# A change to a kernel

A Trainium2 kernel in raw Bass. Each change is traced through the code before it is run; then its result is given, and at the end why.

## The inputs

From the reference program:

~~~python
D_MODEL = 2048
BATCH = 1
SEQ = 256
DEPTH = 1
D_RNN = 2048
RNN_BLOCKS = 16
RNN_BLOCK_W = D_RNN // RNN_BLOCKS
CONV_W = 4
LRU_C = 8.0
HEAD_DIM = 128
HEADS_PER_GROUP = 8
DILATED_GROUPS = ((128, 1), (512, 4), (2048, 16))
N_GROUPS = len(DILATED_GROUPS)
N_ATTN_HEADS = N_GROUPS * HEADS_PER_GROUP
D_QKV = N_ATTN_HEADS * HEAD_DIM
D_ATTN_OUT = HEADS_PER_GROUP * HEAD_DIM
ATTN_BLOCK = 128
ROPE_THETA = 500000.0
ROT_DIM = HEAD_DIM // 4
NORM_EPS = 1e-6
SPLIT_SIZES = (D_RNN, D_RNN, D_QKV, D_QKV, D_QKV, D_ATTN_OUT, D_MODEL, D_MODEL)
D_IN_TOTAL = 2 * D_RNN + 3 * D_QKV + D_ATTN_OUT + 2 * D_MODEL
DEPTH_2 = 2
CTX_LEN = 256
GRID_W = 64
D_MIX = D_MODEL
ATT_WIDTH = D_MIX // 2
POOL_WIDTH = D_MIX // 4
CONV_WIDTH = D_MIX - ATT_WIDTH - POOL_WIDTH
ATT_HEADS = 8
ATT_HD = ATT_WIDTH // (2 * ATT_HEADS)
ATT_VD = 2 * ATT_HD
POOL_WINDOWS = (2, 4, 8, 16)
POOL_GROUPS = len(POOL_WINDOWS)
POOL_GD = POOL_WIDTH // POOL_GROUPS
CONV_K = 31
Q_BLOCK = 128
EPS = 1e-6
def setup_inputs(seed=0):
    out = dict(first_inputs(seed))
    for name, value in second_inputs(seed + 1).items():
        if name != "x":
            out[name + "_2"] = value
    return out
def setup_inputs(seed=0):
    import zlib
    import numpy as np
    out = dict(_drawn_inputs(seed))
    spreads = {}
    factors = {'b_rg': 8.0,
     'b_ig': 8.0,
     'ln_post_g': 3.881,
     'b_mod_2': 4.352,
     'norm_g_2': 5.092,
     'lambda_q1_2': 6.335,
     'lambda_k1_2': 6.06,
     'lambda_q2_2': 7.448,
     'lambda_k2_2': 64.0,
     'subln_g_2': 23.649,
     'pool_scale_2': 8.0,
     'b_dw_2': 34.087,
     'conv_ln_g_2': 32.185,
     'conv_ln_b_2': 64.0}
    for name, (base, spread) in spreads.items():
        noise = np.random.default_rng([zlib.crc32(name.encode()), seed]).standard_normal(out[name].shape)
        drawn = base * np.exp(spread * noise) if base else spread * noise
        out[name] = jnp.asarray(drawn.astype(out[name].dtype))
    for name, factor in factors.items():
        out[name] = (out[name] * factor).astype(out[name].dtype)
    return out
~~~

## The kernel

This version passes the check below. Parts that the changes do not touch are left out, as marked.

~~~python
from collections import namedtuple
from contextlib import ExitStack
import math
import concourse.bass as bass
from concourse import mybir
F32 = mybir.dt.float32
F32R = mybir.dt.float32r
ALU = mybir.AluOpType
ACT = mybir.ActivationFunctionType
AX = mybir.AxisListType
ds = bass.ds
P = 128
T = 256
NT = T // P
D = 2048
KT = D // P
CH = 512
EPS = 1e-6
D_RNN = 2048
HG = 8
# ... lines 21 to 35 left out
NCH = D // CH
# ... lines 37 to 41 left out
HP = H2 // 2
# ... lines 43 to 50 left out
SCALE2 = float(D // 2 // (2 * H2)) ** -0.5
STRAIGHT = 4
# ... lines 53 to 136 left out
        first = AT[h][2 * x.values * t]
# ... lines 138 to 155 left out
class Chain:
    def __init__(self, sem):
        self.sem, self.base, self.n = sem, 0, 0
    def link(self, ins):
        ins.then_inc(self.sem, 1)
        self.n += 1
        return self.base + self.n
    def wait(self, eng, value=None):
        eng.wait_ge(self.sem, self.base + self.n if value is None else value)
    def enter(self, step, per):
        self.first = self.base + self.n
# ... lines 167 to 171 left out
def build_program(nc, t, out):
    with ExitStack() as ctx:
        KB = 1024
        base = nc.sbuf_base + (-nc.sbuf_base) % 64
        def at(name, off, shape, dt=F32):
            return nc.alloc_sbuf_tensor_at(name, shape, dt, offset=base + off)
# ... lines 178 to 199 left out
        o_hi = at("o_hi", regO, [P, HG, T], F32R)
        o_lo = at("o_lo", regO + 8 * KB, [P, HG, T], F32R)
# ... lines 202 to 252 left out
        sm = at("sm", cm + 4096, [P, 64])
# ... lines 254 to 276 left out
        vc = at("vc", regO + 8 * KB, [P, NT, H2 * P])
        H = KB // 2
# ... lines 279 to 288 left out
        qkT2 = at("qkT2", rt + 57 * H, [P, 2, CH])
        prb = at("prb", rt + 65 * H, [P, 4, CH])
        prb_r = turned_view("prb", rt + 65 * H, [P, 4, CH])
        aT = at("aT", rt + 81 * H, [P, 8, P])
        o2s = at("o2s", rt + 89 * H, [P, 2, NT, P])
        rtmp2 = at("rtmp2", rt + 93 * H, [P, NT, CH])
        kcs = at("kcs", rt + 101 * H, [P, 2, T])
# ... lines 296 to 334 left out
        X = [ctx.enter_context(nc.psum_tensor(f"aux{a}", [P, CH], F32)) for a in range(4)]
        LNPRE, CONVW, CONVB, BRG, BIG = 0, 16, 80, 96, 112
# ... lines 337 to 345 left out
        roped, qkT_ps, qkT_sb, scores_ps, masked, negmax, probs = (
            sem(n) for n in ("roped", "qkT_ps", "qkT_sb", "scores_ps", "masked", "negmax", "probs"))
        pT_ps, pT_sb, pv_ps, og_ready, oT_ps, oT_hi, oT_lo = (
# ... lines 349 to 361 left out
            def at(self, name, value):
                use = self.use - (name == "roped")
                return self.sems[name], self.totals[name] * use + value
# ... lines 365 to 376 left out
        WHOLE = dict(
# ... lines 378 to 381 left out
            aT_ps=H2, aT_sb=2 * H2, pv_ps=H2, o_sb=H2, sq=2 * H2, ms=HP, sd=HP, og=4 * HP, oT_ps=HP, o_hi=HP, o_lo=HP,
# ... lines 383 to 509 left out
        def _(sp):
# ... lines 511 to 513 left out
            def tokens(m):
# ... lines 515 to 658 left out
                def link(ins):
                    nonlocal n
                    ins.then_inc(S["win"], 1)
                    n += 1
                    pool.wait_ge(*S.at("win", n))
# ... lines 664 to 685 left out
                        pool.tensor_copy(kcs[:, :, :], kc[:, 2 * p:2 * p + 2, :]).then_inc(S["keys_r"], 4)
# ... lines 687 to 749 left out
        def _(pe):
            def turn(dst, src):
                return pe.transpose(dst.bitcast(F32R), src, ident[:, :])
# ... lines 753 to 771 left out
            def scores(p, g):
                for h in range(2):
                    pe.wait_ge(qkT_sb, 6 * p + 2 * g + h + 1)
                    x = X[h]
                    pe.matmul(x[:, 0:P], qkT[:, h, 0:P], qkT[:, h, 2 * P:3 * P], start=True, stop=True)
                    pe.matmul(x[:, P:3 * P], qkT[:, h, P:2 * P], qkT[:, h, 2 * P:4 * P],
                              start=True, stop=True).then_inc(scores_ps, 1)
# ... lines 779 to 789 left out
            def pv(p, h):
                pe.wait_ge(pT_sb, 2 * p + h + 1)
                if h == 0:
                    pe.wait_ge(masked, 6 * p + 6)
                else:
                    pe.wait_ge(og_ready, 2 * p + 1)
                hs = slice(h * P, (h + 1) * P)
                o = X[2][:, P:2 * P]
                for g in range(NG):
                    pe.matmul(o, pT[:, 3 * g], vt[:, g, 0, hs], start=g == 0, stop=g == NG - 1)
                o = X[2][:, 2 * P:3 * P]
                for g in range(NG):
                    pe.matmul(o, pT[:, 3 * g + 1], vt[:, g, 0, hs], start=g == 0, stop=False)
                    last = pe.matmul(o, pT[:, 3 * g + 2], vt[:, g, 1, hs], start=False, stop=g == NG - 1)
                last.then_inc(pv_ps, 1)
            def t_o(p):
                pe.wait_ge(og_ready, 2 * p + 2)
                pe.wait_ge(pT_sb, 2 * p + 2)
                for h in range(2):
                    for m in range(NT):
                        last = turn(X[2][:, (2 * h + m) * P:(2 * h + m + 1) * P], og_r[:, m, h, :])
                last.then_inc(oT_ps, 1)
# ... lines 812 to 973 left out
            def context_keys(s):
                S = ST[s]
                q = QA(s)
                for c in range(4):
                    if c >= 2:
                        pe.wait_ge(*S.at("ev_act", c - 1))
                        pe.wait_ge(*S.at("ev_dve", c - 1))
                    else:
                        pair_free(s, c)
                    for g in range(8):
# ... lines 984 to 987 left out
                        if c in (1, 2) and g == 4:
                            pe.wait_ge(*S.at("ev_act", c))
                            pe.wait_ge(*S.at("ev_dve", c))
# ... lines 991 to 993 left out
            def stream(s):
# ... lines 995 to 999 left out
                def t_qk(p, first):
                    if rotary:
                        pe.wait_ge(*S.at("roped", 8 * (p + 1)))
                    else:
                        pe.wait_ge(*S.at("ev_dve", STRAIGHT + 2 * p + 1))
                        pe.wait_ge(*S.at("ev_act", STRAIGHT + 2 * p + 1))
                    for h in range(2):
# ... lines 1007 to 1013 stand in the diff
                                last = turn(X[h][:, (2 * j + m) * P:(2 * j + m + 1) * P], qk2_r[:, m, (2 * j + h) * P:(2 * j + h + 1) * P])
                        last.then_inc(S["qkT_ps"], 1)
                def scores(p, h):
                    if h == 0:
                        pe.wait_ge(*S.at("qkT_sb", 4 * p + 4))
                        pe.wait_ge(*S.at("keys_r", 4 * p + 4))
                        pe.wait_ge(*S.at("o_sb", 2 * p))
                    else:
                        pe.wait_ge(*S.at("aT_sb", 4 * p + 2))
                        pe.wait_ge(*S.at("o_hi", p))
                        pe.wait_ge(*S.at("o_lo", p))
# ... lines 1025 to 1040 stand in the diff
                        pe.wait_ge(*S.at("o_sb", 2 * p))
                    for m in range(NT):
                        for k in range(nk):
                            last = turn(X[m + h][:, k * P:(k + 1) * P], prb_r[:, m, k * P:(k + 1) * P])
                    last.then_inc(S["aT_ps"], 1)
                def pv(p, h):
                    pe.wait_ge(*S.at("aT_sb", 4 * p + 2 * h + 2))
                    if h == 0:
                        pe.wait_ge(*S.at("prob", 8 * p + 8))
                    else:
                        pe.wait_ge(*S.at("o_sb", 2 * p + 1))
                    pe.wait_ge(*S.at("ev_act", STRAIGHT + 2 * p + 2))
                    pe.wait_ge(*S.at("ev_dve", STRAIGHT + 2 * p + 2))
                    for m in range(NT):
                        for k in range(nk):
                            own = s != 0 and k < 2
                            v = vg[:, k, h * P:(h + 1) * P] if own else vc[:, k % 2, ds(256 * p + P * h, P)]
                            last = pe.matmul(X[3][:, (2 * h + m) * P:(2 * h + m + 1) * P], aT[:, 4 * m + k], v,
                                             start=k == 0, stop=k == nk - 1)
                    last.then_inc(S["pv_ps"], 1)
                def t_o(p):
                    pe.wait_ge(*S.at("og", 4 * p + 4))
                    for h in range(2):
                        for m in range(NT):
                            last = turn(X[2][:, (2 * h + m) * P:(2 * h + m + 1) * P], og2_r[:, h, m])
                    last.then_inc(S["oT_ps"], 1)
                q = QA(s)
                for n in range(32):
                    mod_visit(q + n)
                    if n == 20:
                        pe.wait_ge(*S.at("ev_dve", 2))
                        eight(0, stg_r, 0).then_inc(S["uT_ps"], 1)
                    if n == 28:
                        pe.wait_ge(*S.at("ev_dve", 3))
                        pe.wait_ge(*S.at("ev_act", 3))
# ... lines 1076 to 1078 left out
                    if g == 0 and c >= 2:
                        pe.wait_ge(*S.at("ev_act", c - 1))
                        pe.wait_ge(*S.at("ev_dve", c - 1))
                    elif g == 0:
                        pair_free(s, c)
                    products(pe, q, n, (c + flip) % 2, 2 * g, a_hi, a_lo, g == 0, g == 7)
                def iteration(p, level):
                    q = QP(s, p)
                    for n in range(SGP):
                        mod_visit(q + n)
                        if level == 0:
                            if n == 8:
                                pe.wait_ge(*S.at("ev_dve", 4))
                                pe.wait_ge(*S.at("up_r", 2))
                                eight(0, stg2_r, 0).then_inc(S["gpT_ps"], 1)
                                pe.wait_ge(*S.at("win", 12))
                                pe.wait_ge(*S.at("pool_in", 32))
                                pe.wait_ge(*S.at("up_r", 2))
                                if s:
                                    pe.wait_ge(mod_chunk, len(SUMS) - (s == 1))
                                for g in range(4):
# ... lines 1100 to 1106 stand in the diff
                                pe.wait_ge(*S.at("prob", 8 * (p - 1) + 4))
                                t_o(p - 2)
                            if n == 7:
                                scores(p - 1, 1)
                            if n == 12:
                                t_probs(p - 1, 1)
# ... lines 1113 to 1122 stand in the diff
                            pe.wait_ge(*S.at("ev_dve", STRAIGHT + 2 * p + (c - 1)))
                        products(pe, q, n, (c + flip) % 2, 2 * g, a_hi, a_lo, g == 0, g == 7)
                iteration(0, 0)
                iteration(1, 1)
                for p in range(2, HP):
                    iteration(p, 2)
                q, p = QT(s), HP - 1
# ... lines 1130 to 1136 stand in the diff
                        pe.wait_ge(*S.at("ev_act", EV))
                        pe.wait_ge(*S.at("ev_dve", EV))
                        for m in range(NT):
# ... lines 1140 to 1161 stand in the diff
                            tokens = slice(m * P, (m + 1) * P)
                            for k in range(4):
                                pe.matmul(X[m][:, :], c_hi[:, k, tokens], wpw_hi[region][:, k], start=k == 0, stop=False)
                                pe.matmul(X[m][:, :], c_lo[:, k, tokens], wpw_hi[region][:, k], start=False, stop=False)
                                last = pe.matmul(X[m][:, :], c_hi[:, k, tokens], wpw_lo[region][:, k], start=False, stop=k == 3)
                        last.then_inc(S["pw_ps"], 1)
                        t_o(p)
# ... lines 1169 to 1176 left out
                    if n < 8:
                        if n == 0:
                            pe.wait_ge(*S.at("ev_act", EV - 1))
                            pe.wait_ge(*S.at("ev_dve", EV - 1))
                        products(pe, q, n, flip, 2 * n, a_hi, a_lo, n == 0, n == 7)
                        continue
                    c, j = OUT_ORDER[n - 8]
                    if j == 0:
# ... lines 1185 to 1187 left out
                        elif c == 1:
                            pe.wait_ge(*S.at("ev_act", EV + 1))
                            pe.wait_ge(*S.at("ev_dve", EV + 1))
                        else:
                            pe.wait_ge(*S.at("res", 2 * NT * (c - 2) + NT))
                    if j in (2, 3):
                        pe.wait_ge(*S.at("o_hi", j + 1))
# ... lines 1195 to 1210 left out
        def _(act):
# ... lines 1212 to 1255 left out
            def softmax_exp(p):
                for h in range(2):
# ... lines 1258 to 1260 left out
                    act.activation(v0, v0, ACT.Exp, bias=small[:, 8 + 2 * h:9 + 2 * h],
                                   accum_out=small[:, 12 + 2 * h:13 + 2 * h]).then_inc(probs, 1)
                    act.activation(v1, v1, ACT.Exp, bias=small[:, 9 + 2 * h:10 + 2 * h],
                                   accum_out=small[:, 13 + 2 * h:14 + 2 * h]).then_inc(probs, 1)
# ... lines 1265 to 1279 left out
            def gate_sigmoids(p, rest):
                act.wait_ge(gates_ps, 2 * p + 1 + rest)
                for kind, j in [(1, 2), (1, 3)] if rest else [(0, 0), (0, 1), (0, 2), (0, 3), (1, 0), (1, 1)]:
                    bank = X[j // 2] if kind == 0 else X[2 - j // 2 * 2]
                    act.activation((ra, ib)[kind][:, j], bank[:, (j % 2) * T:(j % 2 + 1) * T], ACT.Sigmoid,
                                   bias=cols_a[:, ds((BRG, BIG)[kind] + 4 * p + j, 1)]).then_inc(gates_sb, 1)
# ... lines 1286 to 1412 left out
            def context_keys(s):
                S = ST[s]
                q = QA(s)
                for n in range(32):
# ... lines 1417 to 1426 left out
                    if n in (15, 23):
# ... lines 1428 to 1431 left out
                        for j in range(2):
                            act.activation(kc[:, 4 * c + 2 * j:4 * c + 2 * j + 2, :], pair_of(X[j], 0), ACT.Copy).then_inc(S["kT_sb"], 1)
                    if n == 27:
                        act.wait_ge(split_used, STR_SG[s] + 24)
                        act.wait_ge(mod_rows, rows_after(11, 4))
                        act.activation(vc[:, 1, 0:CH], acc[0][1][:, :], ACT.Copy).then_inc(S["ev_act"], 1)
            def stream(s):
# ... lines 1439 to 1444 left out
                def qkT_copy(p):
                    for h in range(2):
                        act.wait_ge(*S.at("qkT_ps", 2 * p + h + 1))
                        act.wait_ge(*S.at("sc_ps", 2 * p))
                        if s == 1 and p == 0 and h == 0:
                            act.wait_ge(mod_rows, OPS_BEFORE[11])
                        if s:
                            act.activation(kq_hi[h][:, 0:2 * T], X[h][:, :], ACT.Copy).then_inc(S["qkT_sb"], 1)
                            continue
                        if p == 0 and h == 0:
                            act.wait_ge(mod_rows, rows_after(9, 2))
                        act.activation(qkT2[:, h, 0:T], X[h][:, 0:T], ACT.Copy).then_inc(S["qkT_sb"], 1)
                        dst = kc[:, ds(2 * p + h, 1), :].rearrange("p a c -> p (a c)")
                        act.activation(dst, X[h][:, T:2 * T], ACT.Copy).then_inc(S["qkT_sb"], 1)
                    if s:
                        act.wait_ge(*(ST[0].at("qkT_sb", 2 * H2) if s == 1 else ST[2].at("kT_sb", 4)))
                        for h in range(2):
                            act.activation(kq_hi[h][:, 2 * T:], kc[:, 2 * p + h, :], ACT.Copy).then_inc(S["qkT_sb"], 1)
                def exps(p, h):
                    act.wait_ge(*S.at("nmax", 2 * p + h + 1))
                    act.wait_ge(*S.at("aT_ps", 2 * p + h))
# ... lines 1466 to 1471 stand in the diff
                    for m in range(NT):
                        act.activation(aT[:, 4 * m:4 * m + nk], X[m + h][:, 0:nk * P].rearrange("p (b c) -> p b c", b=nk),
                                       ACT.Copy).then_inc(S["aT_sb"], 1)
                def squares(p):
                    act.wait_ge(*S.at("o_sb", 2 * p + 2))
                    for h in range(2):
                        for m in range(NT):
                            act.activation(og2[:, h, m], o2s[:, h, m], ACT.Square,
                                           accum_out=sm[:, 24 + 2 * h + m:25 + 2 * h + m]).then_inc(S["sq"], 1)
                def roots(p):
                    act.wait_ge(*S.at("ms", p + 1))
                    act.activation(sm[:, 32:36], sm[:, 28:32], ACT.Sqrt).then_inc(S["sd"], 1)
                def o_high(p):
# ... lines 1485 to 1487 left out
                    act.activation(b_hi[:, ds(2 * p, 2), :], pair_of(X[2], 0), ACT.Copy).then_inc(S["o_hi"], 1)
                def vg_read(p, last):
                    act.wait_ge(split_used, HEAD_SG[s] + 16 + SGP * p)
                    act.wait_ge(*S.at("og", 4 * p))
                    act.wait_ge(*S.at("pv_ps", 2 * p))
                    for m in range(NT):
                        act.activation(vg[:, m, 256:512], pair[1][m][:, 256:512], ACT.Sigmoid).then_inc(S["vsig"], 1)
                    dst = vc[:, 1, ds(256 * p, 256)] if s == 0 else vg[:, 1, 0:256]
                    act.activation(dst, pair[1][1][:, 0:256], ACT.Copy).then_inc(S["ev_act"], 1)
                q = QA(s)
                for n in range(32):
                    hi(act, q, n)
                    if s == 0 and n == 3:
                        act.wait_ge(split_used, STR_SG[0])
                        act.activation(y_tc[:, 1, CH * (NCH - 1):], acc[1][1][:, :], ACT.Copy).then_inc(y_act, 1)
# ... lines 1503 to 1522 left out
                    if n == 18:
# ... lines 1524 to 1527 left out
                        act.activation(stg2[:, 1], pair[1][1][:, :], ACT.Sigmoid).then_inc(S["ev_act"], 1)
                    if n == 24:
                        act.wait_ge(*S.at("uT_ps", 1))
                        for j in range(2):
                            act.activation(upad[:, 2 * j:2 * j + 2, PADW:PADW + T], pair_of(X[j], 0), ACT.Copy).then_inc(S["upad_r"], 1)
                    if n == 26:
                        done(3)
                        act.activation(stg[:, 1], pair[0][1][:, :], ACT.Copy).then_inc(S["ev_act"], 1)
                    if n == 31:
                        act.wait_ge(*S.at("upT_ps", 1))
                        for j in range(2):
                            act.activation(upl[:, 2 * j:2 * j + 2, PADW:PADW + T], pair_of(X[j], 0), ACT.Copy).then_inc(S["up_r"], 1)
                def iteration(p, level):
                    q = QP(s, p)
                    for n in range(SGP):
                        hi(act, q, n)
                        if level == 0:
                            if n == 2:
                                done(4)
                                act.activation(stg2[:, 0], pair[1][0][:, :], ACT.Sigmoid)
                                act.activation(stg2[:, 1], pair[1][1][:, :], ACT.Sigmoid).then_inc(S["ev_act"], 1)
                            if n == 10:
                                act.wait_ge(*S.at("gpT_ps", 1))
                                for j in range(2):
                                    act.activation(gp[:, 2 * j:2 * j + 2, :], pair_of(X[j], 0), ACT.Copy).then_inc(S["gp_r"], 1)
                            if n == 13:
                                act.wait_ge(*S.at("yp", 4))
                                act.activation(b_hi[:, 8:12, :], win_a[:, :, 0:T], ACT.Copy).then_inc(S["yp_hi"], 1)
                        if level >= 1:
                            if level >= 2 and n == 1:
                                roots(p - 2)
# ... lines 1559 to 1572 stand in the diff
                            act.wait_ge(*S.at("qkT_ps", 2 * p))
                            act.activation(qk2[:, 1], pair[0][1][:, :], ACT.Copy).then_inc(S["ev_act"], 1)
                        if n == 15:
                            qkT_copy(p)
                            if level >= 1:
                                squares(p - 1)
# ... lines 1579 to 1581 left out
                    iteration(p, 2)
                q, p = QT(s), HP - 1
                for n in range(TAIL):
                    hi(act, q, n)
                    if n == 0:
                        roots(p - 1)
# ... lines 1588 to 1602 stand in the diff
                            act.activation(cT[:, 2 * j:2 * j + 2, :], pair_of(pair[1][j], 0), ACT.Copy).then_inc(S["cT_sb"], 1)
                        act.wait_ge(*S.at("cT_sb", 2))
                        for j in range(4):
                            g, b = LNG + 4 * l + j, LNB + 4 * l + j
                            i = act.activation(lnsig[:, j], cT[:, j], ACT.Sigmoid, scale=cols_b[:, g:g + 1], bias=cols_b[:, b:b + 1])
                        i.then_inc(S["conv_act"], 1)
                    if n == 10:
                        act.wait_ge(split_used, TAIL_SG[s] + 8)
                        act.activation(stg[:, 0], pair[0][0][:, :], ACT.Sigmoid)
                        act.activation(stg[:, 1], pair[0][1][:, :], ACT.Sigmoid).then_inc(S["ev_act"], 1)
                    if n == 11:
                        aT_copy(p, 1)
                    if n == 12:
                        act.wait_ge(*S.at("ln_y", 1))
                        act.activation(c_hi[:, :, :], cT[:, :, :], ACT.Copy).then_inc(S["conv_act"], 1)
                        act.wait_ge(*S.at("pw_in", 64))
                        for j in range(2):
                            act.activation(wpw_hi[region][:, 2 * j:2 * j + 2, :], wpw[region][:, 2 * j:2 * j + 2, :],
                                           ACT.Copy).then_inc(S["conv_act"], 1)
# ... lines 1622 to 1627 left out
                    if n == 19:
# ... lines 1629 to 1631 left out
                        elif s == 1:
                            act.wait_ge(gate_out, 16 * 10)
                        for j in range(2):
                            act.activation(b_hi[:, 12 + 2 * j:14 + 2 * j, :], pair_of(X[j], 0), ACT.Copy).then_inc(S["yc_hi"], 1)
# ... lines 1636 to 1641 left out
            def final_squares(c):
                act.wait_ge(*ST[3].at("res", 2 * NT * (c + 1)))
                cs = slice(CH * c, CH * (c + 1))
                for m in range(NT):
                    i = 24 + NT * c + m
                    act.activation(squares_out[1][:, m, cs], xo[:, m, cs], ACT.Square,
                                   accum_out=small[:, i:i + 1]).then_inc(ss_ready, 1)
# ... lines 1649 to 1668 left out
        def _(dve):
# ... lines 1670 to 1765 left out
            def row_max(p):
                dve.wait_ge(masked, 6 * p + 6)
                for h in range(2):
                    step.link(dve.tensor_reduce(small[:, 8 + 2 * h:9 + 2 * h], s_sb[:, h, :, 0:P], AX.XY, ALU.max, negate=True))
                    dve.tensor_reduce(small[:, 9 + 2 * h:10 + 2 * h], s_sb[:, h, :, P:3 * P], AX.XY, ALU.max,
                                      negate=True).then_inc(negmax, 1)
# ... lines 1772 to 2076 left out
                        dve.tensor_copy(stg[:, 0], acc[c % 2][0][:, :]).then_inc(S["ev_dve"], 1)
                    if n == 27:
                        dve.wait_ge(split_used, STR_SG[s] + 24)
                        dve.tensor_copy(vc[:, 0, 0:CH], acc[0][0][:, :]).then_inc(S["ev_dve"], 1)
            def stream(s, last_stage_end):
# ... lines 2082 to 2087 left out
                def rope(p):
                    dve.wait_ge(tables_in, 16 * 9)
                    dve.wait_ge(*S.at("ev_act", STRAIGHT + 2 * p + 1))
                    dve.wait_ge(*S.at("ev_dve", STRAIGHT + 2 * p + 1))
# ... lines 2092 to 2094 left out
                    step.wait(dve)
                    step.link(dve.tensor_tensor(v, v, cos, ALU.mult))
                    step.wait(dve)
                    half = lambda x, i: x[:, :, :].rearrange("p m (b c) -> p (m b) c", c=32)[:, :, 16 * i:16 * i + 16]
                    dve.tensor_tensor(half(qk2, 0), half(qk2, 0), half(rtmp2, 1), ALU.subtract).then_inc(S["roped"], 4)
                    dve.tensor_tensor(half(qk2, 1), half(qk2, 1), half(rtmp2, 0), ALU.add).then_inc(S["roped"], 4)
                def qk_low(p):
                    if p == 0:
                        dve.wait_ge(*S.at("gpT_ps", 1))
                    for h in range(2):
                        dve.wait_ge(*S.at("qkT_sb", 4 * p + h + 1))
                        dve.wait_ge(*S.at("sc_ps", 2 * p))
                        dve.tensor_tensor(kq_lo[h][:, 0:2 * T], X[h][:, :], kq_hi[h][:, 0:2 * T].bitcast(F32),
                                          ALU.subtract).then_inc(S["keys_r"], 1)
                def maxima(p, h):
                    dve.wait_ge(*S.at("sc_ps", 2 * p + h + 1))
                    for b in range(4):
                        step.link(dve.tensor_reduce(sm[:, 8 + b:9 + b], X[b][:, 0:nk * P], AX.X, ALU.max, negate=True))
                    step.wait(dve)
                    dve.tensor_scalar(sm[:, 12:16], sm[:, 8:12], SCALE2, None, ALU.mult).then_inc(S["nmax"], 1)
                def mix(p, h):
                    dve.wait_ge(*S.at("prob", 8 * p + 4 * h + 4))
                    step.link(dve.reciprocal(sm[:, 22:24], sm[:, 18:20]))
                    step.link(dve.scalar_tensor_tensor(out=sm[:, 52 + 2 * h:54 + 2 * h], in0=sm[:, 16:18], scalar=EPS, in1=sm[:, 16:18],
                                                       op0=ALU.mult, op1=ALU.mult))
                    step.wait(dve)
                    step.link(dve.scalar_tensor_tensor(out=sm[:, 22:24], in0=sm[:, 22:24], scalar=sm[:, 4:5], in1=sm[:, 16:18],
                                                       op0=ALU.mult, op1=ALU.mult))
                    step.wait(dve)
# ... lines 2124 to 2129 stand in the diff
                def means(p):
                    dve.wait_ge(*S.at("sq", 4 * p + 4))
                    dve.scalar_tensor_tensor(out=sm[:, 28:32], in0=sm[:, 24:28], scalar=1.0 / P, in1=sm[:, 52:56],
                                             op0=ALU.mult, op1=ALU.add).then_inc(S["ms"], 1)
                def gate_o(p):
                    dve.wait_ge(*S.at("sd", p + 1))
                    step.link(dve.reciprocal(sm[:, 36:40], sm[:, 32:36]))
                    step.wait(dve)
                    for h in range(2):
                        for m in range(NT):
                            dve.scalar_tensor_tensor(out=og2[:, h, m], in0=o2s[:, h, m], scalar=sm[:, 36 + 2 * h + m:37 + 2 * h + m],
                                                     in1=vg[:, m, 256 + P * h:256 + P * (h + 1)], op0=ALU.mult, op1=ALU.mult).then_inc(S["og"], 1)
                def o_low(p):
                    dve.wait_ge(*S.at("o_hi", p + 1))
                    k = ds(2 * p, 2)
                    dve.tensor_tensor(b_lo[:, k, :], pair_of(X[2]), b_hi[:, k, :].bitcast(F32), ALU.subtract).then_inc(S["o_lo"], 1)
                def vg_read(p):
                    dve.wait_ge(*S.at("vsig", 2 * p + 2))
                    dve.wait_ge(*S.at("ev_act", STRAIGHT + 2 * p + 2))
                    for m in range(NT):
                        step.link(dve.tensor_tensor(vg[:, m, 256:512], vg[:, m, 256:512], pair[1][m][:, 256:512], ALU.mult))
                    dst = vc[:, 0, ds(256 * p, 256)] if s == 0 else vg[:, 0, 0:256]
                    step.link(dve.tensor_copy(dst, pair[1][0][:, 0:256]))
                    step.wait(dve)
# ... lines 2154 to 2158 left out
                    i.then_inc(S["ev_dve"], 1)
# ... lines 2160 to 2178 left out
                for n in range(32):
# ... lines 2180 to 2189 left out
                        dve.tensor_copy(vc[:, 0, CH:2 * CH], acc[1][0][:, :]).then_inc(ST[2]["ev_dve"], 1)
# ... lines 2191 to 2194 left out
                        dve.tensor_copy(stg[:, 0], pair[0][0][:, :]).then_inc(S["ev_dve"], 1)
                    if n == 19:
                        dve.wait_ge(*S.at("ev_act", 2))
                        dve.wait_ge(*S.at("ev_dve", 1))
                        dve.tensor_tensor(stg[:, :, :], stg[:, :, :], stg2[:, :, :], ALU.mult).then_inc(S["ev_dve"], 1)
                    if n == 26:
                        done(3)
                        dve.wait_ge(*S.at("uT_ps", 1))
                        dve.tensor_copy(stg[:, 0], pair[0][0][:, :]).then_inc(S["ev_dve"], 1)
                    if n >= TAP_START:
                        taps(n - TAP_START)
                def iteration(p, level):
                    q = QP(s, p)
                    for n in range(SGP):
                        lo(dve, q, n)
                        mod_sides(q + n)
                        if level == 0:
                            if n == 3:
                                dve.wait_ge(*S.at("ev_act", 4))
                                step.link(dve.tensor_tensor(stg2[:, 0], stg2[:, 0], pair[1][0][:, :], ALU.mult))
                                dve.tensor_tensor(stg2[:, 1], stg2[:, 1], pair[1][1][:, :], ALU.mult).then_inc(S["ev_dve"], 1)
# ... lines 2216 to 2226 left out
                                dve.tensor_tensor(b_lo[:, 8:12, :], win_a[:, :, 0:T], b_hi[:, 8:12, :].bitcast(F32),
                                                  ALU.subtract).then_inc(S["yp_lo"], 1)
                        if level >= 1:
                            if level >= 2 and n == 0:
                                means(p - 2)
# ... lines 2232 to 2250 stand in the diff
                            dve.tensor_copy(qk2[:, 0], pair[0][0][:, :]).then_inc(S["ev_dve"], 1)
                            if not rotary:
                                dve.wait_ge(*S.at("ev_dve", STRAIGHT + 2 * p + 1))
                        if n == 12:
                            if rotary:
# ... lines 2256 to 2262 stand in the diff
                iteration(1, 1)
                for p in range(2, HP):
                    iteration(p, 2)
                def conv_norm(n):
                    if n == 5:
# ... lines 2268 to 2270 left out
                        step.wait(dve)
                        for m in range(NT):
                            dve.bn_aggr(sm[:, 48 + 2 * m:50 + 2 * m], bns[:, m]).then_inc(S["bn"], 1)
                        dve.wait_ge(*S.at("bn", 2))
                        var = sm[:, 48:52].rearrange("p (m v) -> p m v", v=2)[:, :, 1]
                        dve.tensor_scalar(sm[:, 40:42], var, EPS, None, ALU.add).then_inc(S["bn"], 1)
                    if n == 6:
                        dve.wait_ge(*S.at("ln_sd", 1))
                        seq(dve.reciprocal(sm[:, 46:48], sm[:, 44:46]))
                        for m in range(NT):
                            i = dve.tensor_scalar(tcy[:, m], pair[1][m][:, :], sm[:, 48 + 2 * m:49 + 2 * m], sm[:, 46 + m:47 + m],
                                                  ALU.subtract, ALU.mult)
                            step.link(i) if m == 0 else i.then_inc(S["ln_n"], 1)
                    if n == 10:
                        dve.wait_ge(*S.at("cT_sb", 2))
                        for j in range(4):
                            g, b = LNG + 4 * l + j, LNB + 4 * l + j
                            i = dve.tensor_scalar(cz[:, j], cT[:, j], cols_b[:, g:g + 1], cols_b[:, b:b + 1], ALU.mult, ALU.add)
                            step.link(i) if j < 3 else i.then_inc(S["ln_z"], 1)
                    if n == 11:
                        dve.wait_ge(*S.at("conv_act", 1))
                        step.wait(dve)
                        dve.wait_ge(*S.at("ln_z", 1))
                        dve.tensor_tensor(cT[:, :, :], cz[:, :, :], lnsig[:, :, :], ALU.mult).then_inc(S["ln_y"], 1)
                def residual(c):
# ... lines 2296 to 2298 left out
                    cs = slice(CH * c, CH * (c + 1))
# ... lines 2300 to 2302 left out
                    for m in range(NT):
                        dve.tensor_tensor(xo[:, m, cs], xo[:, m, cs], ytmp[:, m], ALU.add).then_inc(S["res"], 1)
# ... lines 2305 to 2309 left out
                q, p = QT(s), HP - 1
                for n in range(TAIL):
                    lo(dve, q, n)
                    mod_sides(q + n)
                    if n == 0:
# ... lines 2315 to 2331 stand in the diff
                        dve.wait_ge(*S.at("ev_act", EV + 1))
# ... lines 2333 to 2339 stand in the diff
                    if n in (13, 14):
                        j = n - 13
                        dve.wait_ge(*S.at("conv_act", j + 3))
                        dve.tensor_tensor(wpw_lo[region][:, 2 * j:2 * j + 2, :], wpw[region][:, 2 * j:2 * j + 2, :],
                                          wpw_hi[region][:, 2 * j:2 * j + 2, :].bitcast(F32), ALU.subtract).then_inc(S["pw_lo"], 1)
# ... lines 2345 to 2348 left out
                    if n == 17:
                        dve.wait_ge(*S.at("pw_ps", 1))
                        dve.wait_ge(*S.at("ev_dve", EV + 1))
# ... lines 2352 to 2355 left out
                    if n == 19:
                        for j in range(2):
                            dve.wait_ge(*S.at("yc_hi", j + 1))
                            k = slice(12 + 2 * j, 14 + 2 * j)
# ... lines 2360 to 2381 left out
            sums = small[:, 24:24 + NT * NCH].rearrange("p (c m) -> p m c", m=NT)
# ... lines 2383 to 2392 left out
def constants():
    import numpy as np
    pos = np.arange(T, dtype=np.float32)
    inv = np.exp(np.float32(-math.log(500000.0)) * np.arange(16, dtype=np.float32) * np.float32(2.0 / 32)).astype(np.float32)
# ... lines 2397 to 2448 left out
~~~

## The check

Each version is built for the chip and then run in the instruction-level simulator with its race detector on. The run must end, and the outputs must be finite and agree with the reference within bounds. A version can fail by a data race, a semaphore race, a deadlock, NaN or inf, wrong values, a read of memory that it has not written, or a refusal by the build. The simulator fills memory that was never written with NaN and refuses most reads of bytes that still belong to an earlier tile. The race detector takes semaphore waits and drains, with what follows from them, as order. Queue order serves between TensorE's matmuls and transposes, except in the row-tile case below; on another engine it does not order a compute instruction's write after an earlier compute instruction's read, whatever the distance. It also counts as data races, when nothing orders them, two engines on one PSUM bank and 32-partition quadrant, reads included; two matmuls from different row tiles of one tiling mode into one bank and quadrant; and two Pool instructions in which different Q7 cores both read or both write the same 16 partitions, the cores being counted from each operand's start partition. A wait on an engine's compute instruction covers its earlier compute instructions. Most reads of SBUF or PSUM bytes last written under another tensor's name are refused, padding included.

## Change 1, to the kernel above

~~~diff
--- before.py
+++ after.py
@@ -1007,7 +1007,7 @@
                         if h == 0 and first:
                             pe.wait_ge(*S.at("gp_r", 2))
                             pe.wait_ge(*S.at("yp", 4))
-                        if h == 1 and not first:
+                        if h == (0 if s == 0 else 1) and not first:
                             pe.wait_ge(*S.at("aT_sb", 4 * p))
                         for j in range(2):
                             for m in range(NT):
@@ -1025,16 +1025,43 @@
                     parts = ((kq_hi[h], kq_hi[h]), (kq_hi[h], kq_lo[h]), (kq_lo[h], kq_hi[h]))
                     for m in range(NT):
                         tokens = slice(m * P, (m + 1) * P)
-                        if s == 0:
-                            for comp in range(2):
-                                r = slice(64 * comp, 64 * comp + 64)
-                                last = pe.matmul(X[2 * comp + m][:, 0:T], qkT2[r, h, tokens], kcs[r, h, :], start=True, stop=True)
-                            continue
                         for i, (q_part, k_part) in enumerate(parts):
                             for comp in range(2):
                                 r = slice(64 * comp, 64 * comp + 64)
                                 last = pe.matmul(X[2 * comp + m][:, :], q_part[r, tokens], k_part[r, T:3 * T], start=i == 0, stop=i == 2)
                     last.then_inc(S["sc_ps"], 1)
+                def scores_both(p):
+                    pe.wait_ge(*S.at("qkT_sb", 4 * p + 4))
+                    pe.wait_ge(*S.at("keys_r", 4 * p + 4))
+                    pe.wait_ge(*S.at("o_sb", 2 * p))
+                    if p >= 2:
+                        pe.wait_ge(*S.at("o_hi", p - 1))
+                        pe.wait_ge(*S.at("o_lo", p - 1))
+                    for h in range(2):
+                        for m in range(NT):
+                            for comp in range(2):
+                                r = slice(64 * comp, 64 * comp + 64)
+                                last = pe.matmul(X[2 * comp + m][:, h * T:(h + 1) * T], qkT2[r, h, m * P:(m + 1) * P], kcs[r, h, :],
+                                                 start=True, stop=True)
+                    last.then_inc(S["sc_ps"], 2)
+                def t_probs_both(p):
+                    pe.wait_ge(*S.at("mixed", 4 * p + 4))
+                    for m in range(NT):
+                        for h in range(2):
+                            for k in range(2):
+                                last = turn(X[m][:, (2 * h + k) * P:(2 * h + k + 1) * P], prb_r[:, m, h * T + k * P:h * T + (k + 1) * P])
+                    last.then_inc(S["aT_ps"], 2)
+                def pv_both(p):
+                    pe.wait_ge(*S.at("aT_sb", 4 * p + 4))
+                    pe.wait_ge(*S.at("prob", 8 * p + 8))
+                    pe.wait_ge(*S.at("ev_act", STRAIGHT + 2 * p + 2))
+                    pe.wait_ge(*S.at("ev_dve", STRAIGHT + 2 * p + 2))
+                    for h in range(2):
+                        for m in range(NT):
+                            for k in range(2):
+                                last = pe.matmul(X[3][:, (2 * h + m) * P:(2 * h + m + 1) * P], aT[:, 4 * m + 2 * h + k],
+                                                 vc[:, k, ds(256 * p + P * h, P)], start=k == 0, stop=k == 1)
+                    last.then_inc(S["pv_ps"], 2)
                 def t_probs(p, h):
                     pe.wait_ge(*S.at("mixed", 4 * p + 2 * h + 2))
                     if h == 1:
@@ -1100,7 +1127,15 @@
                                     last = pe.matmul(X[2 + g // 2][:, (g % 2) * T:(g % 2 + 1) * T], wpl[:, g],
                                                      upl[:, g, PADW:PADW + T], start=True, stop=True)
                                 last.then_inc(S["pool_ps"], 1)
-                        if level >= 1:
+                        if s == 0 and level >= 1:
+                            if level >= 2 and n == 7:
+                                pe.wait_ge(*S.at("prob", 8 * p))
+                                t_o(p - 2)
+                            if n == 7:
+                                t_probs_both(p - 1)
+                            if n == 12:
+                                pv_both(p - 1)
+                        elif level >= 1:
                             if n == 5:
                                 t_probs(p - 1, 0)
                             if level >= 2 and n == 5:
@@ -1113,10 +1148,10 @@
                                 pv(p - 1, 0)
                         if n == (14 if level else 13):
                             t_qk(p, level == 0)
-                        if level >= 1 and n == 14:
+                        if s and level >= 1 and n == 14:
                             pv(p - 1, 1)
                         if n == 15:
-                            scores(p, 0)
+                            scores(p, 0) if s else scores_both(p)
                         c, g = n // 8, n % 8
                         if g == 0:
                             pe.wait_ge(*S.at("ev_act", STRAIGHT + 2 * p + (c - 1)))
@@ -1130,7 +1165,7 @@
                 for n in range(TAIL - (LAST if s == 3 else 0)):
                     mod_visit(q + n)
                     if n == 3:
-                        pe.wait_ge(*S.at("prob", 8 * p + 4))
+                        pe.wait_ge(*S.at("prob", 8 * p + (4 if s else 8)))
                         t_o(p - 1)
                     if n == 3:
                         pe.wait_ge(*S.at("conv", 4))
@@ -1140,22 +1175,22 @@
                             for j in range(4):
                                 last = turn(acc[1 - flip][m][:, j * P:(j + 1) * P], cacc_r[:, j, m * P:(m + 1) * P])
                         last.then_inc(S["cb_ps"], 1)
-                    if n == 4:
+                    if s and n == 4:
                         t_probs(p, 0)
                     if n == 6:
-                        scores(p, 1)
+                        scores(p, 1) if s else t_probs_both(p)
                     if n == 7:
                         pe.wait_ge(*S.at("ln_n", 1))
                         for j in range(4):
                             for m in range(NT):
                                 last = turn(acc[1 - flip][j // 2][:, (2 * (j % 2) + m) * P:(2 * (j % 2) + m + 1) * P], tcy_r[:, m, j * P:(j + 1) * P])
                         last.then_inc(S["cT_ps"], 1)
-                    if n == 8:
+                    if s and n == 8:
                         pv(p, 0)
-                    if n == 10:
+                    if s and n == 10:
                         t_probs(p, 1)
                     if n == 12:
-                        pv(p, 1)
+                        pv(p, 1) if s else pv_both(p)
                     if n == 16:
                         pe.wait_ge(*S.at("pw_lo", 3))
                         for m in range(NT):
@@ -1466,6 +1501,19 @@
                     for b in range(4):
                         act.activation(prb[:, b, 0:nk * P], X[b][:, 0:nk * P], ACT.Exp, bias=sm[:, 12 + b:13 + b], scale=SCALE2,
                                        accum_out=sm[:, 16 + b:17 + b]).then_inc(S["prob"], 1)
+                def exps_both(p):
+                    act.wait_ge(*S.at("nmax", 2 * p + 2))
+                    act.wait_ge(*S.at("aT_ps", 2 * p))
+                    for h in range(2):
+                        for b in range(4):
+                            act.activation(prb[:, b, h * T:(h + 1) * T], X[b][:, h * T:(h + 1) * T], ACT.Exp,
+                                           bias=sm[:, 56 + 2 * b + h:57 + 2 * b + h], scale=SCALE2,
+                                           accum_out=sm[:, 16 - 4 * h + b:17 - 4 * h + b]).then_inc(S["prob"], 1)
+                def aT_copy_both(p):
+                    act.wait_ge(*S.at("aT_ps", 2 * p + 2))
+                    act.wait_ge(*S.at("pv_ps", 2 * p))
+                    for m in range(NT):
+                        act.activation(aT[:, 4 * m:4 * m + 4], X[m][:, :].rearrange("p (b c) -> p b c", b=4), ACT.Copy).then_inc(S["aT_sb"], 2)
                 def aT_copy(p, h):
                     act.wait_ge(*S.at("aT_ps", 2 * p + h + 1))
                     act.wait_ge(*S.at("pv_ps", 2 * p + h))
@@ -1559,14 +1607,14 @@
                             if n == 2:
                                 vg_read(p - 1, False)
                             if n == 3:
-                                exps(p - 1, 0)
-                            if level >= 2 and n == 6:
+                                exps(p - 1, 0) if s else exps_both(p - 1)
+                            if level >= 2 and n == (6 if s else 8):
                                 o_high(p - 2)
-                            if n == 7:
-                                aT_copy(p - 1, 0)
-                            if n == 10:
+                            if n == (7 if s else 9):
+                                aT_copy(p - 1, 0) if s else aT_copy_both(p - 1)
+                            if s and n == 10:
                                 exps(p - 1, 1)
-                            if n == 14:
+                            if s and n == 14:
                                 aT_copy(p - 1, 1)
                         if n == 11:
                             act.wait_ge(split_used, HEAD_SG[s] + 8 + SGP * p)
@@ -1588,15 +1636,16 @@
                     if n == 1:
                         vg_read(p, True)
                     if n == 2:
-                        exps(p, 0)
+                        exps(p, 0) if s else exps_both(p)
                     if n == 4:
                         o_high(p - 1)
                     if n == 5:
-                        aT_copy(p, 0)
+                        if s:
+                            aT_copy(p, 0)
                         act.wait_ge(*S.at("bn", 3))
                         act.activation(sm[:, 44:46], sm[:, 40:42], ACT.Sqrt).then_inc(S["ln_sd"], 1)
                     if n == 8:
-                        exps(p, 1)
+                        exps(p, 1) if s else aT_copy_both(p)
                     if n == 9:
                         act.wait_ge(*S.at("cT_ps", 1))
                         for j in range(2):
@@ -2124,6 +2173,31 @@
                     for m in range(NT):
                         dve.scalar_tensor_tensor(out=prb[:, m, 0:nk * P], in0=prb[:, 2 + m, 0:nk * P], scalar=sm[:, 22 + m:23 + m],
                                                  in1=prb[:, m, 0:nk * P], op0=ALU.mult, op1=ALU.add).then_inc(S["mixed"], 1)
+                def maxima_both(p):
+                    dve.wait_ge(*S.at("sc_ps", 2 * p + 2))
+                    for b in range(4):
+                        step.link(dve.tensor_reduce(sm[:, 56 + 2 * b:58 + 2 * b], X[b][:, :].rearrange("p (h c) -> p h c", h=2), AX.X,
+                                                    ALU.max, negate=True))
+                    step.wait(dve)
+                    dve.tensor_scalar(sm[:, 56:64], sm[:, 56:64], SCALE2, None, ALU.mult).then_inc(S["nmax"], 2)
+                def mix_both(p):
+                    for h in range(2):
+                        inv, sums = sm[:, 22 - 12 * h:24 - 12 * h], 16 - 4 * h
+                        dve.wait_ge(*S.at("prob", 8 * p + 4 * h + 4))
+                        step.link(dve.reciprocal(inv, sm[:, sums + 2:sums + 4]))
+                        step.link(dve.scalar_tensor_tensor(out=sm[:, 52 + 2 * h:54 + 2 * h], in0=sm[:, sums:sums + 2], scalar=EPS,
+                                                           in1=sm[:, sums:sums + 2], op0=ALU.mult, op1=ALU.mult))
+                        step.wait(dve)
+                        step.link(dve.scalar_tensor_tensor(out=inv, in0=inv, scalar=sm[:, 4:5], in1=sm[:, sums:sums + 2],
+                                                           op0=ALU.mult, op1=ALU.mult))
+                        step.wait(dve)
+                        for m in range(NT):
+                            dve.scalar_tensor_tensor(out=prb[:, m, h * T:(h + 1) * T], in0=prb[:, 2 + m, h * T:(h + 1) * T],
+                                                     scalar=sm[:, 22 - 12 * h + m:23 - 12 * h + m], in1=prb[:, m, h * T:(h + 1) * T],
+                                                     op0=ALU.mult, op1=ALU.add).then_inc(S["mixed"], 1)
+                def o_copy_both(p):
+                    dve.wait_ge(*S.at("pv_ps", 2 * p + 2))
+                    dve.tensor_copy(o2s[:, :].rearrange("p h m c -> p (h m c)"), X[3][:, :]).then_inc(S["o_sb"], 2)
                 def o_copy(p, h):
                     dve.wait_ge(*S.at("pv_ps", 2 * p + h + 1))
                     dve.tensor_copy(o2s[:, h].rearrange("p m c -> p (m c)"), X[3][:, T * h:T * h + T]).then_inc(S["o_sb"], 1)
@@ -2232,19 +2306,21 @@
                             if level >= 2 and n == 1:
                                 gate_o(p - 2)
                             if n == 2:
-                                maxima(p - 1, 0)
+                                maxima(p - 1, 0) if s else maxima_both(p - 1)
                             if n == 3:
                                 vg_read(p - 1)
-                            if n == 4:
+                            if s and n == 4:
                                 mix(p - 1, 0)
-                            if level >= 2 and n == 7:
+                            if s == 0 and n == 5:
+                                mix_both(p - 1)
+                            if level >= 2 and n == (7 if s else 9):
                                 o_low(p - 2)
-                            if n == 9:
+                            if s and n == 9:
                                 maxima(p - 1, 1)
-                            if n == 11:
+                            if s and n == 11:
                                 mix(p - 1, 1)
                             if n == 13:
-                                o_copy(p - 1, 0)
+                                o_copy(p - 1, 0) if s else o_copy_both(p - 1)
                         if n == 10:
                             dve.wait_ge(split_used, HEAD_SG[s] + 8 + SGP * p)
                             dve.wait_ge(*S.at("qkT_ps", 2 * p))
@@ -2256,7 +2332,7 @@
                                 rope(p)
                         if s and n == 15:
                             qk_low(p)
-                        if level >= 1 and n == 15:
+                        if s and level >= 1 and n == 15:
                             o_copy(p - 1, 1)
                         taps(32 - TAP_START + SGP * p + n)
                 iteration(0, 0)
@@ -2315,17 +2391,19 @@
                         means(p - 1)
                         gate_o(p - 1)
                     if n == 1:
-                        maxima(p, 0)
+                        maxima(p, 0) if s else maxima_both(p)
                     if n == 2:
                         vg_read(p)
-                    if n == 3:
+                    if s and n == 3:
                         mix(p, 0)
+                    if s == 0 and n == 4:
+                        mix_both(p)
                     if n == 5:
                         o_low(p - 1)
                     conv_norm(n)
-                    if n == 7:
+                    if s and n == 7:
                         maxima(p, 1)
-                    if n == 9:
+                    if s and n == 9:
                         mix(p, 1)
                         o_copy(p, 0)
                     if n == 11:
@@ -2333,7 +2411,7 @@
                         step.link(dve.tensor_tensor(stg[:, 0], stg[:, 0], pair[0][0][:, :], ALU.mult))
                         dve.tensor_tensor(stg[:, 1], stg[:, 1], pair[0][1][:, :], ALU.mult).then_inc(S["ev_dve"], 1)
                     if n == 12:
-                        o_copy(p, 1)
+                        o_copy(p, 1) if s else o_copy_both(p)
                     if n == 13:
                         dve.wait_ge(*S.at("conv_act", 2))
                         dve.tensor_tensor(c_lo[:, :, :], cT[:, :, :], c_hi[:, :, :].bitcast(F32), ALU.subtract).then_inc(S["pw_lo"], 1)
~~~

### Trace

1. Hunks in order.
- 1007: `t_qk` for s=0 waits `aT_sb` 4p at h=0 (banks X[0], X[1]).
- 1025: drops the s=0 branch of `scores`; adds `scores_both` (X[0..3], `qkT2`, `kcs`, sc_ps +2), `t_probs_both` (`prb_r` to X[0], X[1], aT_ps +2), `pv_both` (`aT`, `vc` to X[3], pv_ps +2).
- 1100, 1113, 1130, 1140: PE schedule for s=0, in iterations and tail.
- 1466: ACT `exps_both` (`prb`, `sm` 12:20 and 56:64, prob +8) and `aT_copy_both` (`aT`, aT_sb +2 twice).
- 1559, 1588: ACT schedule, iterations and tail up to n=8.
- 2124: DVE `maxima_both`, `mix_both`, `o_copy_both`.
- 2232, 2256, 2315, 2333: DVE schedule.

2. Indices. HP = H2 // 2 and `pv_ps=H2`; with ATT_HEADS = 8, HP = 4. `scores_both` puts head h in columns h*T of X[2*comp+m]. `maxima_both` reduces each bank to two values at `sm` 56+2b+h, which is the bias column of `exps_both`. The sums for h=0 are at 16:20 and for h=1 at 12:16; `mix_both` reads `sums = 16 - 4 * h`. `t_probs_both` puts (h,k) at block 2h+k, `aT_copy_both` keeps it at 4m+2h+k, and `pv_both` reads that index. `o2s` flattens as (h m c), matching X[3] at (2h+m)*P. Values agree.

3. Matmul legality. `scores_both` uses 64-row tiles: comp 0 writes X[0], X[1] and comp 1 writes X[2], X[3], so no two row tiles share a bank. Does the second head's `start=True` damage the first? It clears written bits but not data (the Trainium skill's PSUM page), and neither head accumulates further. Closed.

4. PSUM reuse, middle trip p=2. At n=7 `t_o(0)` writes X[2] after prob 16, so both heads' exps of p=1 have finished reading. `t_probs_both(1)` waits mixed 8, which follows prob 16. `pv_both(1)` waits aT_sb 8 and prob 16 before X[3]. `t_qk(2)` waits aT_sb 8 before X[0]. `scores_both(2)` waits o_sb 4, o_hi 1 and o_lo 1, covering X[3] and X[2]. For p=1 no `t_o` has been issued, so skipping the o_hi wait is right. For p=0, `t_qk` waited `yp` 4, covering the pool outputs in X[2], X[3].

5. SBUF reuse. `exps_both(p)` waits aT_ps 2p, so `prb` has been transposed. The `sm` 12:20 sums are rewritten after nmax of the next p, a DVE instruction later than the previous mix. The 10:12 column is rewritten by DVE after a prob wait that descends from that same nmax. `means(p-2)` reads 52:56; DVE then waits `sd`, which follows it, before `mix_both(p-1)`. `o2s` is rewritten after pv_ps, which PE issues after `t_o` waited og. Other users of `sm` 56:64 could only be in left-out lines.

6. Tail, X[2]. With `scores(p, 1)` gone, is `t_o(3)` at n=16 still held behind `o_low(2)`? `t_o` waits og 16, and `gate_o(3)` needs pv_ps 8, which PE issues at n=12 after waiting `ln_n` at n=7. DVE raises `ln_n` at n=6, after `o_low(2)` at n=5. Closed.

7. Tail on ACT, step by step for s=0, p=3. The diff guards `aT_copy(p, 0)` at n=5 with `if s:` and at n=8 runs `exps(p, 1) if s else aT_copy_both(p)`. The next printed ACT lines, in no hunk, are
`if n == 11:` / `aT_copy(p, 1)`.
No condition on s stands there, so s=0 runs it as well, after `aT_copy_both(3)`.

8. What the extra call does. It waits aT_ps 2p+2 = 8, met by `t_probs_both`, and pv_ps 2p+1 = 7, which the +2 of `pv_both(3)` meets at 8. Can this deadlock? PE reaches n=12 with aT_sb 16 from ACT n=8, and ACT has already executed `hi` through n=11; the printed lines show no PE need for a later ACT step. The inside of `mod_visit` is left out. The call then copies 256 columns of X[1] and X[2] into `aT`. Both banks are written, and `pv_both` has finished with `aT`, so stream 0's values do not change. PE rewrites X[1] and X[2] at n=16 only after `pw_lo` 3, which descends from ACT's `conv_act` at n=12. No race arises here.

9. The count. `then_inc(S["aT_sb"], 1)` for m = 0, 1 adds 2. Stream 0 therefore gives 4 pairs * 4 + 2 = 18, while WHOLE states `aT_sb=2 * H2`, 16. Is the semaphore carried to the next stream? `at` returns `self.sems[name], self.totals[name] * use + value`, and `use = self.use - (name == "roped")` fits a semaphore shared by successive streams, one of them without rope. The constructor is left out, but this expression gives stream 1 a base of 16 with the semaphore already at 18.

10. Stream 1, p=0, which still uses the per-head functions. In iteration 1, PE at n=5 runs `t_probs(0, 0)`, writing X[0], X[1]. At n=7 `scores(0, 1)` waits aT_sb 4*0+2, absolute 18: already met before ACT's `aT_copy(0, 0)`. Its other waits, o_hi 0 and o_lo 0 in the new stream, concern earlier work. It therefore writes X[0] and X[1] with nothing ordering that after ACT's read of the same banks in `aT_copy(0, 0)` at ACT n=7. Does another wait order them? `products` for n=7 comes after `scores` in PE's program, and `hi(act, q, 7)` comes before the copy, so neither does.

11. Likewise `pv(0, 0)` waits aT_sb 18 and prob 8. The prob wait covers `exps(0, 1)` at ACT n=10, which is after the copy, so that read of `aT` may still be ordered. Step 10 has no such cover: `exps(0, 1)` itself depends on `scores(0, 1)`. Later pairs repeat the early release by 2.

12. Is it a semaphore race instead? All aT_sb increments come from ACT in program order, so the count is deterministic; the wait is simply met too soon.

13. Weighing. The merged head functions hold. The leftover `aT_copy(p, 1)` in the ACT tail pushes aT_sb 2 past its total, so in the next stream `scores(0, 1)` and `aT_copy(0, 0)` meet on X[0], X[1] unordered. A data race on those PSUM banks is the forecast; wrong values would follow from it, and a hang through left-out lines is the lesser alternative.

Verdict before the run: it fails with a data race (chance of passing: 4 in 100).

### Result

The version failed with a data race.

~~~text
PsumBankConflict: PSUM bank conflict (core 0): PE WRITE(aux0) and the earlier Activation READ(aux0) both use PSUM bank 4, partitions 0-31, and nothing orders them: the earlier instruction is Activation instruction #979 and engine PE is only synchronized with Activation instructions through #977.
Prior Instruction I-17867 : ACT Activation wait:S[s_pv_ps]>=8 out=[dt.float32@aT_176_set:[[1024, 128], [1, 512]]] in=[dt.float32@aux0_set:[[512, 128], [1, 512]], 0, 1, 0] func=ActivationFunctionType.Copy  update:S[s_aT_sb]++1
Current Instruction I-11192 :  PE Matmult wait:S[s_o_lo]>=4 out=[dt.float32@aux0_set:[[512, 128], [1, 512]]] in=[dt.float32r@kq_hi1_181_set+256:[[768, 64], [1, 512]], dt.float32r@kq_hi1_181_set:[[768, 64], [1, 128]]] start_tensor_calc=True stop_tensor_calc=False tile_size=(64, 128) tile_position=(0, 0) 
~~~

## Trying a fix

Steps 7 to 10 found it. Activation #979 is stream 1's `aT_copy(0, 0)`: `s_pv_ps`>=8 is that stream's base, and it reads 512 columns of aux0. I-11192, with `s_o_lo`>=4 and `kq_hi1`, is `scores(0, 1)`. PE's order reaches only Activation #977. The unguarded `aT_copy(p, 1)` has to go for s=0.

~~~diff
--- before.py
+++ after.py
@@ -1660,5 +1660,5 @@
                         act.activation(stg[:, 0], pair[0][0][:, :], ACT.Sigmoid)
                         act.activation(stg[:, 1], pair[0][1][:, :], ACT.Sigmoid).then_inc(S["ev_act"], 1)
-                    if n == 11:
+                    if s and n == 11:
                         aT_copy(p, 1)
                     if n == 12:
~~~

With the guard, stream 0 raises `aT_sb` by 4 in each of four pairs, 16 in all, which equals `2 * H2`. Stream 1's `scores(0, 1)` then waits for 18, reached only after both copies of `aT_copy(0, 0)`. The other merged counts also match their totals where printed. Removing the call drops no needed order in printed code. What remains is a hidden second fault, for instance another user of `sm` 56:64 in left-out lines. Chance of passing: 80 in 100.

The patched version passed the check.

The run confirms that the guard removes the reported conflict and that the merged stream 0 passes the check; the patched version was not run on a chip. The patch cures the fault: the count returns to its total and no wait is added. It gives up only the leftover copy, whose result nothing reads, and keeps the whole merge. The open risk over `sm` 56:64 did not show in the simulator.

## Why change 1 failed

A wait for at least a count orders an instruction only if earlier increments cannot already have reached that count. With `self.totals[name] * use + value` as the count waited for, each stream that another follows and that `use` counts must add exactly its total.

Before the change, `aT_copy(p, 1)` was one of the two calls that make up each pair's four increments, so the wait did cover `aT_copy(0, 0)`.

By the Trainium skill's PSUM page, a TensorE write meeting a ScalarE read on one bank and quadrant raises an error and mostly gives the reader wrong data, so the fault would show on a chip too if the two overlap (not run).

The trace in hindsight. The forecast was right. Step 10 decided it, on steps 7 and 9, and these hold. Step 7 is loose in calling the `if n == 11:` lines the next printed ACT lines, since the `n == 9` and `n == 10` blocks stand printed before them; the argument does not change.

Step 9 inferred the carried base from `self.totals[name] * use + value`, the constructor being left out; the printed waits settle that for `pv_ps` and `o_lo`, and the passing run supports it for `aT_sb`. Step 8's claim of no deadlock rested on the unseen inside of `mod_visit`; the failing run got as far as stream 1, which supports it for stream 0's tail. Step 5 left other users of `sm` 56:64 open; the patched version settles that for the simulator. Step 13's wrong values were not seen in any run.

To carry over. When per-head calls are merged for one stream, search every schedule, the tail included, for leftover calls of the old helper, and recount each semaphore's per-stream increments against the total used as the next stream's base.
